# A change to a kernel

A Trainium2 kernel in Tile. Each change is traced through the code before it is run; then its result is given, and at the end why.

## The inputs

From the reference program:

~~~python
D_MODEL = 1024
BATCH = 1
SEQ = 512
DEPTH = 1
CHUNK = 64
CONV_CH = D_MODEL
CONV_WIDTH = 31
SG_WIDTH = D_MODEL
SG_HEADS = 8
SG_HEAD_DIM = SG_WIDTH // SG_HEADS
SG_BLOCK = 128
N_GROUPS = 4
EXPERTS_PER_GROUP = 8
N_EXPERTS = N_GROUPS * EXPERTS_PER_GROUP
TOP_K = 2
D_EXPERT = D_MODEL // 2
EXPERT_BLOCK = 256
IN_COLS = 2 * CONV_CH + 2 * SG_WIDTH + 2 * D_MODEL
EPS = 1e-6
N_HEADS_A = 8
HEAD_DIM_A = 64
N_IDX_HEADS = 16
IDX_DIM = 64
TOPK_MAX = 256
N_HEADS_B = 8
QK_NOPE_DIM = 64
QK_ROPE_DIM = 32
V_DIM_B = 64
Q_LORA = 384
KV_LORA = 256
D_MIX = N_HEADS_A * HEAD_DIM_A + N_HEADS_B * V_DIM_B
D_FF = 2816
ROPE_THETA = 10000.0
Q_BLOCK = 128
PROJ_SIZES = (
    N_HEADS_A * HEAD_DIM_A,
    HEAD_DIM_A,
    HEAD_DIM_A,
    N_IDX_HEADS * IDX_DIM,
    IDX_DIM,
    N_IDX_HEADS,
    Q_LORA,
    KV_LORA,
    QK_ROPE_DIM,
)
D_PROJ = sum(PROJ_SIZES)
_drawn_inputs = setup_inputs
def setup_inputs(seed=0):
    out = dict(first_inputs(seed))
    for name, value in second_inputs(seed + 1).items():
        if name != "x":
            out[name + "_2"] = value
    return out
def setup_inputs(seed=0):
    import zlib
    import numpy as np
    out = dict(_drawn_inputs(seed))
    spreads = {}
    factors = {'conv_ln_g': 2.897,
     'sg_ln_g': 3.708,
     'sg_ln_b': 3.307,
     'b_sg': 4.55,
     'b_router_group': 3.818,
     'b_router_expert': 4.312,
     'g_q_lat_2': 5.801,
     'g_kv_lat_2': 3.269,
     'g_ffn2_2': 3.158}
    for name, (base, spread) in spreads.items():
        noise = np.random.default_rng([zlib.crc32(name.encode()), seed]).standard_normal(out[name].shape)
        drawn = base * np.exp(spread * noise) if base else spread * noise
        out[name] = __import__('jax').numpy.asarray(drawn.astype(out[name].dtype))
    for name, factor in factors.items():
        out[name] = (out[name] * factor).astype(out[name].dtype)
    return out
~~~

## The kernel

This version passes the check below. Parts that the changes do not touch are left out, as marked.

~~~python
import math
from contextlib import ExitStack
import concourse.bass as bass
import concourse.tile as tile
from concourse import mybir
F32 = mybir.dt.float32
F32R = mybir.dt.float32r
I32 = mybir.dt.int32
AF = mybir.ActivationFunctionType
ALU = mybir.AluOpType
AX = mybir.AxisListType.X
DRAM = bass.MemoryType.DRAM
PSUM = bass.MemoryType.PSUM
T, D = 512, 1024
NT = T // 128
ND = D // 128
NE, NG, EG, DE = 32, 4, 8, 512
FF = 2816
NF = FF // 128
CW = 31
EPS = 1e-6
BIG = 1.0e30
TAKEN = -3.0e38
TOPK = 128
CONV_LATER = 2000
FFN_FIRST = 2
VLN_LATER = 150
LN_AT = (1, 4, 5)
OUT_AT = (2, 5, 8, 11)
MOE_LOADS, MOE_FIRST = 12, 16
MOE_MORE = {3: 20, 5: 24, 7: 26}
LAST = 2
NI, HA, HB = 16, 8, 8
IDX_SCALE = (NI * 64) ** -0.5
OOB = 1 << 20
VECS = [("norm_mix_g", 8), ("b_in", 48), ("conv_b", 8), ("conv_ln_g", 8), ("conv_ln_b", 8),
        ("b_conv_out", 8), ("b_sg_out", 8), ("b_out", 8), ("norm_ffn_g", 8), ("norm_final_g", 8),
        ("g_ffn1_2", 8), ("g_mix_2", 8), ("g_ffn2_2", 8), ("g_final_2", 8), ("g_q_lat_2", 3),
        ("g_kv_lat_2", 2), ("conv_w", 8 * CW)]
VOFF, _o = {}, 0
for _n, _w in VECS:
    VOFF[_n] = _o
    _o += _w
NV = _o
C_ID, C_U, C_IE, C_ID32, C_ID4, C_TOK, C_SLOT, NC_ = 0, 128, 256, 288, 320, 324, 328, 456
class Blocks:
    def __init__(self, tiles, n, w=512):
        self.tiles, self.n, self.w, self.per = tiles, n, w, 2048 // w
    def __getitem__(self, k):
        t, j = divmod(k, self.per)
        return self.tiles[t][:, j * self.w:(j + 1) * self.w]
class Stream:
    def __init__(self, net, items, loads, ahead):
        self.net, self.items, self.loads, self.ahead = net, items, loads, ahead
        self.raw, self.q, self.nl, self.ns, self.at = {}, [], 0, 0, 0
    def load(self, n):
        while self.nl < min(n, len(self.items)):
            key, fetch, _ = self.items[self.nl]
            if key not in self.raw:
                self.raw[key] = fetch()
            self.nl += 1
    def split(self, n):
        while self.ns < min(n, len(self.items)):
            self.load(self.ns + 1)
            key, _, view = self.items[self.ns]
            self.q.append(self.net.wtile(view(self.raw[key])))
            self.ns += 1
    def __next__(self):
        self.at += 1
        self.load(self.at + self.loads)
        self.split(self.at + self.ahead)
        return self.q.pop(0)
class Net:
    def __init__(self, tc, ctx, A, out):
# ... lines 75 to 77 left out
        self.const = ec(tc.tile_pool(name="const", bufs=1))
        self.p8 = ec(tc.tile_pool(name="p8", bufs=16))
        self.p4 = ec(tc.tile_pool(name="p4", bufs=4))
        self.p2 = ec(tc.tile_pool(name="p2", bufs=5))
        self.wp = ec(tc.tile_pool(name="wp", bufs=3))
        self.sm = ec(tc.tile_pool(name="sm", bufs=2))
        self.pp = ec(tc.tile_pool(name="pp", bufs=8, space=PSUM))
        self.dr = ec(tc.tile_pool(name="dr", bufs=1, space=DRAM))
        c = self.const
        self.x = c.tile([128, ND, T], F32, name="x")
        for k in range(ND):
            nc.sync.dma_start(self.x[:, k, :], A["x"][:, k, :])
        self.vec = c.tile([128, NV], F32, name="vec")
        nc.scalar.dma_start(self.vec, A["vec"])
        self.cc = c.tile([128, NC_], F32, name="cc")
        nc.scalar.dma_start(self.cc, A["cc"])
        self.ident = self.cc[:, C_ID:C_ID + 128]
        self.ones = c.tile([128, 128], F32, name="ones")
        nc.vector.memset(self.ones, 1.0)
        self.table = self.dr.tile([T * NE, 4], I32, name="table")
        self.hrow = self.dr.tile([T, D], F32, name="hrow")
        self.yrow = self.dr.tile([2 * T, D], F32, name="yrow")
        self.pay = c.tile([128, NT, 2, 4], I32, name="pay")
        self.gsq = c.tile([128, ND, 2], F32, name="gsq")
        nc.vector.memset(self.gsq[:, :, 0:1], 1.0)
        gf = self.vec[:, VOFF["norm_final_g"]:VOFF["norm_final_g"] + ND].rearrange("p (k o) -> p k o", o=1)
        nc.vector.tensor_tensor(self.gsq[:, :, 1:2], gf, gf, op=ALU.mult)
        self.g12 = c.tile([128, ND], F32, name="g12")
        o1, o2 = VOFF["norm_final_g"], VOFF["g_ffn1_2"]
        nc.vector.tensor_tensor(self.g12, self.vec[:, o1:o1 + ND], self.vec[:, o2:o2 + ND], op=ALU.mult)
    def v(self, name, k):
        o = VOFF[name] + k
        return self.vec[:, o:o + 1]
    def t8(self, shape, dt=F32):
        return self.p8.tile(shape, dt, name="t8", tag="t8")
    def t4(self, shape, dt=F32):
        return self.p4.tile(shape, dt, name="t4", tag="t4")
    def t2(self, n=512, dt=F32):
        return self.p2.tile([128, n], dt, name="t2", tag="t2")
    def s(self, name, shape, dt=F32, bufs=None):
        return self.sm.tile(shape, dt, name=name, tag=name, bufs=bufs)
    def keep(self, name, shape, dt=F32):
        return self.ph.tile(shape, dt, name=name, tag=name, bufs=1)
    def phase(self):
        return self.tc.tile_pool(name="ph", bufs=1)
    def ps(self):
        return self.pp.tile([128, 512], F32, name="ps", tag="ps")
    def blocks(self, n, dt=F32, w=512):
        return Blocks([self.t8([128, 2048], dt) for _ in range(-(-n * w // 2048))], n, w)
    def hilo(self, hi, lo, src):
        nc = self.nc
        nc.scalar.copy(hi, src)
        nc.vector.tensor_tensor(lo, src, hi.bitcast(F32), op=ALU.subtract)
    def wtile(self, view):
        shape = list(view.shape)
        wh = self.wp.tile(shape, F32R, name="wh", tag="wh")
        wl = self.wp.tile(shape, F32R, name="wl", tag="wl")
        self.hilo(wh, wl, view)
        return wh, wl
    def stream(self, items, loads=4, ahead=2):
        return Stream(self, items, loads, ahead)
    def load8(self, src):
        def f():
            r = self.t8(list(src.shape))
            self.nc.sync.dma_start(r, src)
            return r
        return f
    def load4(self, src):
        def f():
            r = self.t4(list(src.shape))
            self.nc.sync.dma_start(r, src)
            return r
        return f
    def stat_items(self, name, src, ncol):
        return [((name, m // 2), self.load8(src[m // 2]),
                 (lambda r, h=m % 2: r[:, :, h * 128:h * 128 + 128])) for m in ncol]
    def mm3(self, acc, a, b, first, last):
        mm = self.nc.tensor.matmul
        mm(acc, a[1], b[0], start=first, stop=False)
        mm(acc, a[0], b[1], start=False, stop=False)
        mm(acc, a[0], b[0], start=False, stop=last)
    def rsqrt(self, v, n, nm):
        nc = self.nc
        sq = self.s("rs", [128, 8])[:, :n]
        r0 = self.s("r0", [128, 8])[:, :n]
        t = self.s("rt", [128, 8])[:, :n]
        r = self.s(nm, [128, n])
        nc.scalar.activation(sq, v, AF.Sqrt)
        nc.vector.reciprocal(r0, sq)
        nc.vector.tensor_tensor(t, r0, r0, op=ALU.mult)
        nc.vector.tensor_tensor(t, t, v, op=ALU.mult)
        nc.vector.tensor_scalar(t, t, -0.5, 1.5, op0=ALU.mult, op1=ALU.add)
        nc.vector.tensor_tensor(r, r0, t, op=ALU.mult)
        return r
    def colsum(self, *sqs):
        p = self.ps()
        for i in range(NT):
            for n, sq in enumerate(sqs):
                self.nc.tensor.matmul(p[:, 2 * i:2 * i + 2], sq[:, i * 128:i * 128 + 128],
                                      self.ones[:, 0:2], start=n == 0, stop=n == len(sqs) - 1)
        return p[:, 0:8].rearrange("p (a b) -> p a b", b=2)[:, :, 0]
    def rows(self, r):
        p = self.ps()
        for i in range(NT):
            self.nc.tensor.matmul(p[:, i * 128:i * 128 + 128],
                                  r[:, i:i + 1].to_broadcast([128, 128]), self.ident,
                                  start=True, stop=True)
        return p
    def bcast(self, r, nm):
        o = self.keep(nm, [128, 512])
        self.nc.scalar.copy(o, self.rows(r))
        return o
    def sumsq(self, blocks, n, scale=lambda k: 1.0):
        nc = self.nc
        acc = self.t2()
        for k in range(n):
            t = self.t2() if k else acc
            nc.scalar.activation(t, blocks(k), AF.Square, scale=scale(k))
            if k:
                nc.vector.tensor_tensor(acc, acc, t, op=ALU.add)
        return acc
    def rstd(self, acc, n, nm):
        nc = self.nc
        v = self.s("var", [128, NT])
        nc.vector.tensor_scalar(v, self.colsum(acc), 1.0 / n, EPS, op0=ALU.mult, op1=ALU.add)
        return self.rsqrt(v, NT, nm)
    def norm_first(self, gname, each):
        nc = self.nc
        rbc = self.bcast(self.rms(), "rbc")
        xh, xl = self.blocks(ND, F32R), self.blocks(ND, F32R)
        for k in range(ND):
            t = self.t2()
            nc.vector.scalar_tensor_tensor(t, self.x[:, k, :], self.v(gname, k), rbc,
                                           op0=ALU.mult, op1=ALU.mult)
            self.hilo(xh[k], xl[k], t)
            each(k, xh, xl)
        return xh, xl
    def halves(self, g):
        nc = self.nc
        xh, xl = self.blocks(ND, F32R), self.blocks(ND, F32R)
        for k in range(ND):
            nc.scalar.mul(xh[k], self.x[:, k, :], g(k))
            nc.vector.scalar_tensor_tensor(xl[k], self.x[:, k, :], g(k), xh[k].bitcast(F32),
                                           op0=ALU.mult, op1=ALU.subtract)
        return xh, xl
    def rms(self):
        return self.rstd(self.sumsq(lambda k: self.x[:, k, :], ND), D, "rtok")
    def mixer(self):
        nc, A = self.nc, self.A
        mul, add, sub = ALU.mult, ALU.add, ALU.subtract
        w1 = A["w_in"]
        items = self.stat_items("w1", w1, range(16))
        for c in range(8, 12):
            for h in range(2):
                items.append((("w1", c), self.load8(w1[c]),
                              (lambda r, h=h: r[:, 4 * h:4 * h + 4, :])))
        items += self.stat_items("w1", w1, range(24, 48))
        for nm in ("w_sg_out", "w_conv_out", "w_out"):
            items += self.stat_items(nm, A[nm], range(8))
        st = self.stream(items)
        st.split(3)
        ready = []
        def start(k, xh, xl):
            if k == 0:
                ready.extend((st.q.pop(0), self.ps()) for _ in range(2))
                st.at += 2
            for (wh, wl), acc in ready:
                self.mm3(acc, (wh[:, k], wl[:, k]), (xh[k], xl[k]), k == 0, k == ND - 1)
        xh, xl = self.norm_first("norm_mix_g", start)
        def proj():
            if ready:
                return ready.pop(0)[1]
            wh, wl = next(st)
            acc = self.ps()
            for k in range(ND):
                self.mm3(acc, (wh[:, k], wl[:, k]), (xh[k], xl[k]), k == 0, k == ND - 1)
            return acc
        y = self.blocks(ND)
        sm = self.keep("ysum", [128, 512])
        for c in range(ND):
            a1 = proj()
            a2 = proj()
            if c % 3 == 0:
                gps = self.t8([128, 3, 544])
                nc.gpsimd.memset(gps[:, :, 0:32], 0.0)
            gp = gps[:, c % 3, :]
            t2 = self.t2()
            nc.scalar.activation(t2, a2, AF.Sigmoid, bias=self.v("b_in", 8 + c))
            nc.vector.scalar_tensor_tensor(gp[:, 32:544], a1, self.v("b_in", c), t2, op0=add, op1=mul)
            with self.tc.high_priority(offset=-CONV_LATER):
                for j in range(CW):
                    w = self.v("conv_w", c * CW + j)
                    src = gp[:, 2 + j:2 + j + 512]
                    if j == 0:
                        nc.scalar.activation(y[c], src, AF.Identity, bias=self.v("conv_b", c), scale=w)
                    else:
                        nc.vector.scalar_tensor_tensor(y[c], src, w, y[c], op0=mul, op1=add)
                if c == 1:
                    nc.vector.tensor_tensor(sm, y[0], y[1], op=add)
                elif c > 1:
                    nc.vector.tensor_tensor(sm, sm, y[c], op=add)
        brow = self.t8([128, 2, 1024])
        nc.gpsimd.dma_start(brow[:, 0, :], A["b_v"].partition_broadcast(128))
        nc.gpsimd.dma_start(brow[:, 1, :], A["sg_ln_g"].partition_broadcast(128))
        brow2 = self.t8([128, 2, 1024])
        nc.gpsimd.dma_start(brow2[:, 0, :], A["sg_ln_b"].partition_broadcast(128))
        nc.gpsimd.dma_start(brow2[:, 1, :], A["b_sg"].partition_broadcast(128))
        wsg = self.t8([128, 8, 128])
        nc.gpsimd.dma_start(wsg, A["w_sg"])
        nc.gpsimd.memset(wsg[64:128, :, 0:64], 0.0)
        v2 = [self.t8([128, 2, 1024]) for _ in range(2)]
        V = [v2[i // 2][:, i % 2, :] for i in range(NT)]
        self.clear()
        for c in range(4):
            accs = [self.ps() for _ in range(NT)]
            for h in range(2):
                wh, wl = next(st)
                for i in range(NT):
                    tk = slice(i * 128, i * 128 + 128)
                    for k in range(4):
                        kk = 4 * h + k
                        self.mm3(accs[i][:, 0:256], (xh[kk][:, tk], xl[kk][:, tk]), (wh[:, k], wl[:, k]),
                                 kk == 0, kk == ND - 1)
            for i in range(NT):
                cs = slice(c * 256, c * 256 + 256)
                nc.vector.tensor_tensor(V[i][:, cs], accs[i][:, 0:256], brow[:, 0, cs], op=add)
                nc.scalar.activation(V[i][:, cs], V[i][:, cs], AF.Gelu)
        with self.tc.high_priority(offset=-VLN_LATER):
            self.value_norm(V, brow, brow2)
        u = self.blocks(ND)
        for m in range(ND):
# ... lines 309 to 311 left out
        for h in range(8):
            p = self.ps()
            for n in range(NT):
                nc.tensor.matmul(p[:, n * 128:n * 128 + 128], V[n][:, h * 128:h * 128 + 128],
                                 wsg[:, h, :], start=True, stop=True)
            t = self.t2()
            b = brow2[:, 1, h * 128:h * 128 + 128].rearrange("p (o q) -> p o q", o=1)
# ... lines 319 to 328 left out
        def proj2(rh, rl):
            wh, wl = next(st)
            acc = self.ps()
            for k in range(ND):
                self.mm3(acc, (wh[:, k], wl[:, k]), (rh[k], rl[k]), k == 0, k == ND - 1)
            return acc
        mean = rt = acc = None
        for m in range(ND):
            pacc = proj2(sh, sl)
            nc.vector.scalar_tensor_tensor(gb[m], pacc, self.v("b_sg_out", m), gb[m], op0=add, op1=mul)
            if m == LN_AT[0]:
                mean = self.ps()
                nc.tensor.matmul(mean, self.ones, sm, start=True, stop=True)
                for k in range(ND):
                    nc.vector.scalar_tensor_tensor(y[k], mean, -1.0 / D, y[k], op0=mul, op1=add)
                acc = self.sumsq(lambda k: y[k], ND)
            if m == LN_AT[1]:
                rt = self.rstd(acc, D, "rconv")
# ... lines 347 to 372 left out
    def value_norm(self, V, brow, brow2):
# ... lines 374 to 380 left out
        vr = self.s("var", [128, NT])
        nc.vector.tensor_scalar(vr, mv[:, :, 1], EPS, None, op0=ALU.add)
        r = self.rsqrt(vr, NT, "lnr")
        mr = self.s("lnm", [128, NT])
        nc.vector.scalar_tensor_tensor(mr, mv[:, :, 0], -1.0, r, op0=ALU.mult, op1=ALU.mult)
        for i in range(NT):
            nc.scalar.activation(V[i], V[i], AF.Identity, bias=mr[:, i:i + 1], scale=r[:, i:i + 1])
            nc.vector.tensor_tensor(V[i], V[i], brow[:, 1, :], op=ALU.mult)
            nc.vector.tensor_tensor(V[i], V[i], brow2[:, 0, :], op=ALU.add)
    def slots(self):
        nc = self.nc
        ini = self.t2(T * NE // 128 * 4, I32)
        ini4 = ini.rearrange("p (a c) -> p a c", c=4)
        nc.gpsimd.memset(ini4[:, :, 0:2], OOB)
        nc.gpsimd.memset(ini4[:, :, 2:4], 0)
        nc.gpsimd.dma_start(self.table.rearrange("(p a) c -> p (a c)", p=128), ini)
        tok = self.cc[:, C_TOK:C_TOK + NT].rearrange("p (i o) -> p i o", o=1)
        for j in range(2):
            nc.vector.tensor_copy(self.pay[:, :, j, 0:1], tok)
            nc.vector.tensor_scalar(self.pay[:, :, j, 1:2], tok, float(j * T), None, op0=ALU.add)
    def clear(self):
        z = self.t4([128, D])
        self.nc.gpsimd.memset(z, 0.0)
        for j in range(2 * NT):
            self.nc.gpsimd.dma_start(self.yrow[j * 128:j * 128 + 128, :], z)
    def router(self):
        nc, W = self.nc, NG + NE
        wr = self.t2(ND * W).rearrange("p (k w) -> p k w", k=ND)
        nc.gpsimd.dma_start(wr, self.A["w_router"])
        self.lg = lg = self.ps()
        self.hsq = acc = self.t2()
        self.hrows = rows = [self.t4([128, D]) for _ in range(NT)]
        tp = {}
        def step(k):
            hT = self.t2()
            nc.scalar.mul(hT, self.x[:, k, :], self.v("norm_ffn_g", k))
            t = acc if k == 0 else self.t2()
            nc.scalar.activation(t, self.x[:, k, :], AF.Square)
            if k:
                nc.vector.tensor_tensor(acc, acc, t, op=ALU.add)
            if k % 4 == 0:
                tp.update((i, self.ps()) for i in range(NT))
            for i in range(NT):
                nc.tensor.matmul(lg[:, i * W:i * W + W], hT[:, i * 128:i * 128 + 128], wr[:, k, :],
                                 start=k == 0 and i == 0, stop=k == ND - 1, skip_group_check=True)
            for i in range(NT):
                nc.tensor.transpose(tp[i][:, k % 4 * 128:k % 4 * 128 + 128],
                                    hT[:, i * 128:i * 128 + 128], self.ident)
            if k % 4 == 3:
                h = k // 4
                for i in range(NT):
                    nc.scalar.copy(rows[i][:, h * 512:h * 512 + 512], tp[i])
        return step
    def weights(self, e, ws):
        items = []
        gv, uv, dv = (w.rearrange("(k p) f -> p k f", p=128) for w in ws)
        for kq in range(4):
            for nm, src in (("g", gv), ("u", uv)):
                h = kq // 2
                items.append(((nm, e, h), self.load8(src[:, 4 * h:4 * h + 4, :]),
                              (lambda r, q=kq % 2: r[:, 2 * q:2 * q + 2, :])))
        for k in range(4):
            items.append((("d", e, k // 2), self.load8(dv[:, 2 * (k // 2):2 * (k // 2) + 2, :]),
                          (lambda r, q=k % 2: r[:, q:q + 1, :])))
        return items[0:8], items[8:12]
    def moe_stream(self):
        A = self.A
        self.W3 = (A["w_gate"], A["w_up"], A["w_down"])
        wi = [self.weights(e, [w[e] for w in self.W3]) for e in range(NE)]
        items = list(wi[0][0])
        for e in range(NE):
            items += (wi[e + 1][0] if e + 1 < NE else []) + wi[e][1]
        self.mst = self.stream(items, loads=MOE_LOADS)
        self.mst.load(MOE_FIRST)
    def moe(self):
        nc, A, tc = self.nc, self.A, self.tc
        mul, add, sub = ALU.mult, ALU.add, ALU.subtract
        br = self.keep("br", [128, NG + NE])
        nc.gpsimd.dma_start(br, A["b_router"].partition_broadcast(128))
        W = NG + NE
        lg, rows = self.lg, self.hrows
        rt = self.rstd(self.hsq, D, "rtok")
        L = self.keep("lg", [128, NT, W])
        for i in range(NT):
            nc.vector.scalar_tensor_tensor(L[:, i, :], lg[:, i * W:i * W + W], rt[:, i:i + 1], br,
                                           op0=mul, op1=add)
        hrow, yrow, table, pay = self.hrow, self.yrow, self.table, self.pay
        def small(nm, w, dt=F32):
            return self.keep(nm, [128, NT, w], dt)
        def col(off, w):
            return self.cc[:, off:off + w].rearrange("p (o w) -> p o w", o=1).to_broadcast([128, NT, w])
        def bc(t, w):
            return t.to_broadcast([128, NT, w])
        def red(nm, src, op):
            o = small(nm, 1)
            nc.vector.tensor_reduce(o, src, axis=AX, op=op)
            return o
        def first(nm, src, mx, w, desc):
            e = small(nm, w)
            nc.vector.tensor_tensor(e, src, bc(mx, w), op=ALU.is_equal)
            nc.vector.tensor_tensor(e, e, col(desc, w), op=mul)
            m = red(nm + "m", e, ALU.max)
            nc.vector.tensor_tensor(e, e, bc(m, w), op=ALU.is_equal)
            return e
        G, E = L[:, :, 0:NG], L[:, :, NG:W]
# ... lines 486 to 514 left out
        O = small("O", NE)
        nc.vector.tensor_tensor(O, o1, o2, op=add)
        P = small("P", NE)
# ... lines 518 to 521 left out
        fl = "p i e -> p (i e)"
        nc.tensor.matmul(rk[:, 0:128], self.cc[:, C_U:C_U + 128], O.rearrange(fl), start=True, stop=False)
        nc.tensor.matmul(rk[:, 0:128], self.ones, P.rearrange(fl), start=False, stop=True)
        row = small("row", NE)
        nc.vector.scalar_tensor_tensor(row, rk[:, 0:128].rearrange("p (i e) -> p i e", e=NE), float(NE),
                                       col(C_IE, NE), op0=mul, op1=add)
        sel = self.t2()
        for i in range(NT):
            nc.vector.tensor_scalar(sel[:, i * 128:i * 128 + 128], self.cc[:, C_SLOT:C_SLOT + 128],
                                    row[:, i, 0:1], O[:, i, 0:1], op0=ALU.is_equal, op1=mul)
        xp = [self.ps() for _ in range(2)]
        for k in range(ND):
            for i in range(NT):
                nc.tensor.matmul(xp[k // 4][:, k % 4 * 128:k % 4 * 128 + 128],
                                 rows[i][:, k * 128:k * 128 + 128], sel[:, i * 128:i * 128 + 128],
                                 start=i == 0, stop=i == NT - 1)
        xT = self.t8([128, 2, D], F32R)
# ... lines 539 to 542 left out
        tmp = small("tmp", NE)
        for j, o in enumerate((o1, o2)):
            nc.vector.tensor_tensor(tmp, row, o, op=mul)
            rr = red("rr%d" % j, tmp, ALU.add)
# ... lines 547 to 551 left out
        NR = T * NE
        prev = []
        for i in range(NT):
            for j in range(2):
                ins = nc.gpsimd.indirect_dma_start(
                    table, bass.IndirectOffsetOnAxis(ap=dest[:, i, j:j + 1], axis=0),
                    pay[:, i, j, :], None, bounds_check=NR - 1, oob_is_err=False)
                for q in prev:
                    tc.declare_no_dep(ins.ins, q.ins, reason="distinct rows")
                prev.append(ins)
        cn = self.ps()
        nc.tensor.matmul(cn[:, 0:NE], self.ones, O[:, NT - 1, :], start=True, stop=False)
        nc.tensor.matmul(cn[:, 0:NE], self.ones, P[:, NT - 1, :], start=False, stop=True)
        cm = self.keep("cm", [128, 4])
        nc.vector.tensor_reduce(cm[:, 0:1], cn[:, 0:NE], axis=AX, op=ALU.max)
        nc.vector.tensor_scalar(cm[:, 1:2], cm[:, 0:1], 128.5, 1.0, op0=ALU.is_gt, op1=add)
        for q in (256.5, 384.5):
            nc.vector.tensor_scalar(cm[:, 2:3], cm[:, 0:1], q, None, op0=ALU.is_gt)
            nc.vector.tensor_tensor(cm[:, 1:2], cm[:, 1:2], cm[:, 2:3], op=add)
        rounds = self.keep("rounds", [128, 1], I32)
        tab = self.keep("tab", [128, NE, 4], I32)
        trow = table.rearrange("(r e) c -> r (e c)", e=NE)
        nc.gpsimd.dma_start(tab.rearrange("p e c -> p (e c)"), trow[0:128, :])
        xts = [self.t8([128, D]) for b in range(2)]
        for b in range(2):
            nc.gpsimd.memset(xts[b], 0.0)
        st = self.mst
        a = self.expert_up(st, xT, tab[:, 0, :])
        for e in range(NE):
            aT = self.expert_tr(a)
            if e + 1 < NE:
                xT = self.expert_x(xts[(e + 1) % 2], tab[:, e + 1, :], hrow)
                a = self.expert_up(st, xT, tab[:, e + 1, :])
            if e == NE - LAST:
                ys = []
                for i in range(NT):
                    ya = self.t8([128, 2, D])
                    nc.gpsimd.dma_start(ya, yrow.rearrange("(j i p) d -> i p j d", j=2, p=128)[i])
                    ys.append(ya)
            y = self.expert_down(st, aT, tab[:, e, :])
            if e < NE - LAST:
                nc.gpsimd.indirect_dma_start(yrow, bass.IndirectOffsetOnAxis(ap=tab[:, e, 1:2], axis=0), y, None,
                                             bounds_check=2 * T - 1, oob_is_err=False)
            else:
                self.expert_add(y, tab[:, e, :])
            if e == NE - LAST:
                for i, ya in enumerate(ys):
                    self.add_rows(i, ya)
        self.fst = self.ffn_stream(A["w1_gate"], A["w1_up"], A["w1_down"])
        self.fst.load(FFN_FIRST)
        tc.keep_in_program_order(nc.vector.tensor_copy(rounds, cm[:, 1:2]))
        nr = nc.values_load(rounds[0:1, 0:1], min_val=1, max_val=NT)
        with tc.For_i(1, nr, 1) as b:
            with tc.For_i(0, NE, 1) as e:
                tb = self.keep("tabx", [128, 4], I32)
                nc.sync.dma_start(tb, trow[bass.ds(b * 128, 128), bass.ds(e * 4, 4)])
                ws = [w[bass.ds(e, 1)].rearrange("o k f -> (o k) f") for w in self.W3]
                st = self.stream(sum(self.weights(0, ws), []))
                aT = self.expert_tr(self.expert_up(st, self.expert_x(xts[0], tb, hrow), tb))
                self.expert_add(self.expert_down(st, aT, tb), tb)
    def add_rows(self, i, ya):
        nc = self.nc
        nc.vector.tensor_tensor(ya[:, 0], ya[:, 0], ya[:, 1], op=ALU.add)
        for h in range(2):
            p = self.ps()
            for k in range(4):
                nc.tensor.transpose(p[:, k * 128:k * 128 + 128],
                                    ya[:, 0, (4 * h + k) * 128:(4 * h + k) * 128 + 128], self.ident)
            xs = self.x[:, 4 * h:4 * h + 4, i * 128:i * 128 + 128]
            nc.vector.tensor_tensor(xs, xs, p.rearrange("p (k t) -> p k t", t=128), op=ALU.add)
    def expert_add(self, y, tab):
        nc = self.nc
        tok = self.s("tokf", [128, 1])
        nc.vector.tensor_scalar(tok, tab[:, 0:1], float(NE), -4.0 * 128 * NE, op0=ALU.mult, op1=ALU.add)
        off = self.s("toff", [128, NT])
        nc.vector.tensor_scalar(off, self.cc[:, C_ID4:C_ID4 + NT], 128.0 * NE, tok, op0=ALU.mult, op1=ALU.add)
        sel = self.t2(512, F32R)
        for i in range(NT):
            nc.vector.tensor_scalar(sel[:, i * 128:i * 128 + 128], self.cc[:, C_SLOT:C_SLOT + 128],
                                    off[:, i:i + 1], None, op0=ALU.is_equal)
        yT = self.t8([128, 2, D], F32R)
        self.hilo(yT[:, 0], yT[:, 1], y)
        for k in range(ND):
            p = self.ps()
            for j in (1, 0):
                nc.tensor.matmul(p, yT[:, j, k * 128:k * 128 + 128], sel, start=j == 1, stop=j == 0)
            nc.vector.tensor_tensor(self.x[:, k, :], self.x[:, k, :], p, op=ALU.add)
    def expert_x(self, xt, tab, hrow):
        nc = self.nc
        nc.gpsimd.indirect_dma_start(xt, None, hrow, bass.IndirectOffsetOnAxis(ap=tab[:, 0:1], axis=0),
                                     bounds_check=T - 1, oob_is_err=False)
        xT = self.t8([128, 2, D], F32R)
        for h in range(2):
            p = self.ps()
            for k in range(4):
                nc.tensor.transpose(p[:, k * 128:k * 128 + 128],
                                    xt[:, (4 * h + k) * 128:(4 * h + k) * 128 + 128], self.ident)
            hs = slice(h * 512, h * 512 + 512)
            self.hilo(xT[:, 0, hs], xT[:, 1, hs], p)
        return xT
    def expert_up(self, st, xT, tab):
        nc = self.nc
        r = tab.bitcast(F32)[:, 3:4]
        pg, pu = self.ps(), self.ps()
        for kq in range(4):
            gw, uw = next(st), next(st)
            for acc, (wh, wl) in ((pg, gw), (pu, uw)):
                for q in range(2):
                    k = 2 * kq + q
                    ks = slice(k * 128, k * 128 + 128)
                    self.mm3(acc, (xT[:, 0, ks], xT[:, 1, ks]), (wh[:, q], wl[:, q]), k == 0, k == ND - 1)
        sg = self.t2()
        nc.scalar.activation(sg, pg, AF.Silu, scale=r)
        a = self.t2()
        nc.vector.scalar_tensor_tensor(a, pu, r, sg, op0=ALU.mult, op1=ALU.mult)
        return a
    def expert_tr(self, a):
        nc = self.nc
        p = self.ps()
        for k in range(4):
            nc.tensor.transpose(p[:, k * 128:k * 128 + 128], a[:, k * 128:k * 128 + 128], self.ident)
        aT = self.t4([128, 2, 512], F32R)
        self.hilo(aT[:, 0], aT[:, 1], p)
        return aT
    def expert_down(self, st, aT, tab):
        nc = self.nc
        tf = tab.bitcast(F32)
        py = [self.ps(), self.ps()]
        for k in range(4):
            wh, wl = next(st)
            ks = slice(k * 128, k * 128 + 128)
            for h in range(2):
                hs = slice(h * 512, h * 512 + 512)
                self.mm3(py[h], (aT[:, 0, ks], aT[:, 1, ks]), (wh[:, 0, hs], wl[:, 0, hs]), k == 0, k == 3)
        y = self.t4([128, D])
        for h in range(2):
            nc.scalar.mul(y[:, h * 512:h * 512 + 512], py[h], tf[:, 2:3])
        return y
    def rms2(self):
        nc = self.nc
        p = self.ps()
        for k in range(ND):
            sq = self.t2()
            nc.scalar.activation(sq, self.x[:, k, :], AF.Square)
            for i in range(NT):
                nc.tensor.matmul(p[:, 2 * i:2 * i + 2], sq[:, i * 128:i * 128 + 128], self.gsq[:, k, :],
                                 start=k == 0 and i == 0, stop=k == ND - 1, skip_group_check=True)
        p2 = p[:, 0:8].rearrange("p (a b) -> p a b", b=2)
        v = self.s("var", [128, NT])
        nc.vector.tensor_scalar(v, p2[:, :, 0], 1.0 / D, EPS, op0=ALU.mult, op1=ALU.add)
        r1 = self.rsqrt(v, NT, "rtok")
        v = self.s("var2", [128, NT])
        nc.vector.scalar_tensor_tensor(v, p2[:, :, 1], 1.0 / D, r1, op0=ALU.mult, op1=ALU.mult)
        nc.vector.tensor_tensor(v, v, r1, op=ALU.mult)
        nc.vector.tensor_scalar(v, v, EPS, None, op0=ALU.add)
        r2 = self.rsqrt(v, NT, "rtok2")
        nc.vector.tensor_tensor(r2, r2, r1, op=ALU.mult)
        return r1, r2
    def rms2_rows(self, rs):
        rbc = self.bcast(rs[1], "rbc")
        b1 = self.rows(rs[0])
        for k in range(ND):
            xk = self.x[:, k, :]
            self.nc.vector.scalar_tensor_tensor(xk, xk, self.v("norm_final_g", k), b1, op0=ALU.mult, op1=ALU.mult)
        return rbc
    KC = [(0, 8), (8, 8), (16, 6)]
    def ffn_stream(self, wg, wu, wd):
        items = []
        for m in range(NF):
            for nm, w in (("g", wg), ("u", wu)):
                items.append(((nm, m), self.load4(w[m]), (lambda r: r)))
        items += [(("d", m2, j), self.load8(wd[m2][:, k0:k0 + n, :]),
                   (lambda r, h=h: r[:, :, h * 128:h * 128 + 128]))
                  for m2 in range(4) for j, (k0, n) in enumerate(self.KC) for h in range(2)]
        return self.stream(items)
    def ffn(self, st, g, rms, rows):
        nc = self.nc
        mul, add = ALU.mult, ALU.add
        st.split(2)
        xh, xl = self.halves(g)
        ab, pairs, rbc = [], {}, None
        for m in range(NF):
            pairs[m] = []
            for j in range(2):
                wh, wl = next(st)
                acc = self.ps()
                for k in range(ND):
                    self.mm3(acc, (wh[:, k], wl[:, k]), (xh[k], xl[k]), k == 0, k == ND - 1)
                pairs[m].append(acc)
            if m == 1:
                r = rms()
            if m == 2:
                rbc = rows(r)
            for q in (list(pairs) if rbc is not None else []):
                accs = pairs.pop(q)
                if q % 2 == 0:
                    ab.append(self.t8([128, 2, 2, 512], F32R))
                t = self.t2()
                nc.vector.tensor_tensor(t, accs[0], rbc, op=mul)
# ... lines 751 to 755 left out
        for m2 in range(4):
            accs = [self.ps(), self.ps()]
            for k0, n in self.KC:
                for h in range(2):
                    wh, wl = next(st)
                    for k in range(n):
                        kk = k0 + k
# ... lines 763 to 765 left out
            for h in range(2):
                xm = self.x[:, 2 * m2 + h, :]
                nc.vector.scalar_tensor_tensor(xm, accs[h], 0.5, xm, op0=mul, op1=add)
    def rope_rows(self, acc, tab, n):
        nc = self.nc
        a, b = self.t2(), self.t2()
        nc.vector.tensor_tensor(a[0:n], acc[0:n], tab[0:n], op=ALU.mult)
        nc.vector.tensor_tensor(b[0:n], acc[n:2 * n], tab[n:2 * n], op=ALU.mult)
        return a, b
    def attention(self):
        nc, A = self.nc, self.A
        mul, add, sub = ALU.mult, ALU.add, ALU.subtract
        def tok_items(nm, w, c):
            return [((nm, c), self.load8(w[c]), (lambda r, h=h: r[:, 4 * h:4 * h + 4, :])) for h in range(2)]
        wf, wqi, wqa = A["w_f"], A["w_qi"], A["w_qa"]
        items = self.stat_items("wf", wf, [0])
# ... lines 782 to 784 left out
        for c in range(2):
            items += tok_items("qa", wqa, c)
        st = self.stream(items)
        st.split(2)
        xh, xl = self.halves(lambda k: self.v("g_mix_2", k))
        ct = self.t8([128, 4, 512])
        nc.scalar.dma_start(ct[:, 0:3], A["ct"])
# ... lines 792 to 795 left out
        def proj():
            wh, wl = next(st)
            acc = self.ps()
            for k in range(ND):
                self.mm3(acc, (wh[:, k], wl[:, k]), (xh[k], xl[k]), k == 0, k == ND - 1)
            return acc
        def key(acc):
            a, b = self.rope_rows(acc, ktab, 64)
            r = self.t2()
            nc.vector.tensor_tensor(r[0:64], a[0:64], b[0:64], op=add)
            nc.vector.tensor_tensor(r[64:128], a[0:64], b[0:64], op=add)
            k = self.t4([128, 2, 512], F32R)
            self.hilo(k[:, 0], k[:, 1], r)
            return k
        def project(tiles, n):
            accs = {i: self.ps() for i in tiles}
            for h in range(2):
                wh, wl = next(st)
                for i in tiles:
                    tk = slice(i * 128, i * 128 + 128)
                    for k in range(4):
                        kk = 4 * h + k
                        self.mm3(accs[i][:, 0:n], (xh[kk][:, tk], xl[kk][:, tk]), (wh[:, k], wl[:, k]),
                                 kk == 0, kk == ND - 1)
            return accs
        def rotate(accs):
            m = len(accs)
            tp = [self.ps(), self.ps()]
            q = self.t8([128, 4, m * 128], F32R)
            for j, (i, acc) in enumerate(accs.items()):
                t = self.t2()
                a, b = t[:, 0:256], t[:, 256:512]
                def tab(o):
                    return t3[:, i, 32 * o:32 * o + 32].rearrange("p (o d) -> p o d", o=1)
                c8 = "p (h d) -> p h d"
# ... lines 831 to 840 left out
            A, B = slice(0, 64), slice(64, 128)
# ... lines 842 to 845 left out
        def dots(p, q, h, js, k, e):
            mm = nc.tensor.matmul
            mm(p, q[:, h, js], k[:, 1, 0:e], start=True, stop=False)
            mm(p, q[:, h, js], k[:, 0, 0:e], start=False, stop=True)
# ... lines 850 to 865 left out
        def rotate_qi(c):
            for i in later:
                nc.scalar.mul(wb[:, i, 4 * c:4 * c + 4], accs[c][i][:, 256:260], rti[:, i:i + 1])
            qi[c] = rotate(accs.pop(c))
# ... lines 870 to 920 left out
        def latent_rstd(ss, n, gname):
            v = self.s("var", [128, NT])
            nc.vector.tensor_scalar(v, self.colsum(ss), 1.0 / (128 * n), None, op0=mul)
            nc.vector.tensor_tensor(v, v, rt, op=mul)
            nc.vector.tensor_tensor(v, v, rt, op=mul)
            nc.vector.tensor_scalar(v, v, EPS, None, op0=add)
            r = self.rsqrt(v, NT, "rl" + gname)
            nc.vector.tensor_tensor(r, r, rt, op=mul)
            return r
        lqh, lql, sq = latent(3, "g_q_lat_2")
# ... lines 931 to 961 left out
        def mix_tile(j):
            if j in mh:
                return mh[j], ml[j]
            t = self.t8([128, 2, 2, 512], F32R)
            for q in range(2):
                mh[j + q], ml[j + q] = t[:, 0, q], t[:, 1, q]
            return mh[j], ml[j]
# ... lines 969 to 990 left out
            def score(p, i):
                tk = slice(i * 128, i * 128 + 128)
                e = 128 * (i + 1)
                self.mm3(p, (qk[0:96, 0, tk], qk[0:96, 1, tk]), (qk[0:96, 2, 0:e], qk[0:96, 3, 0:e]), True, True)
            return score, lambda s: Vm[:, s, h * 64:h * 64 + 64]
        def choose(r):
            for i in later:
                w = sc[:, i - 1, 0:128 * (i + 1)]
                m8 = self.s("m8_%d" % i, [128, 8])
                nc.vector.max(m8, w)
                nc.vector.match_replace(w, m8, w, TAKEN)
        def dsa_head(h):
            def score(p, i):
                dots(p, qa[h // 4], h % 4, slice(i * 128, i * 128 + 128), ka, 128 * (i + 1))
            return score, lambda s: Va[:, s, :]
# ... lines 1006 to 1014 left out
        def project_out(j, cs):
            ws = [next(st3) for c in cs]
            accs = [self.ps() for m in range(2 * len(cs))]
            for n, k in enumerate(ks[j]):
                for m, acc in enumerate(accs):
                    (wh, wl), o = ws[m // 2], slice(m % 2 * 128, m % 2 * 128 + 128)
                    self.mm3(acc, (wh[:, n, o], wl[:, n, o]), (mh[k], ml[k]), n == 0, n == 3)
            for m, acc in enumerate(accs):
                xm = self.x[:, 2 * cs[0] + m, :]
                nc.vector.tensor_tensor(xm, acc, xm, op=add)
# ... lines 1025 to 1035 left out
    PO = [0, 128, 384, 768]
    SO = [0, 512, 896, 1152]
    def head_scores(self, score, bias, scale, rs):
# ... lines 1039 to 1041 left out
        P = self.t8([128, 1280])
# ... lines 1043 to 1045 left out
        def part(i):
            return P[:, self.PO[i]:self.PO[i] + 128 * (i + 1)]
# ... lines 1048 to 1061 left out
        tb = [self.ps() for _ in range(3)]
# ... lines 1063 to 1089 left out
    def heads(self, kind, lag=2):
        P, V, S, R = {}, {}, {}, {}
# ... lines 1092 to 1103 left out
    def finish(self):
        nc = self.nc
        acc = self.sumsq(lambda k: self.x[:, k, :], ND)
        rbc = self.bcast(self.rstd(acc, D, "rtok"), "rbc")
        for k in range(ND):
            o = self.t2()
            nc.vector.scalar_tensor_tensor(o, self.x[:, k, :], self.v("g_final_2", k), rbc,
                                           op0=ALU.mult, op1=ALU.mult)
            nc.sync.dma_start(self.out[k * 128:k * 128 + 128, :], o)
    def dump(self):
        for k in range(ND):
            self.nc.sync.dma_start(self.out[k * 128:k * 128 + 128, :], self.x[:, k, :])
def layout(inputs):
# ... lines 1117 to 1119 left out
    def chunks(w, n):
        K, M = w.shape
        return np.ascontiguousarray(w.reshape(K // 128, 128, M // n, n).transpose(2, 1, 0, 3))
    def cols(v):
        return v.reshape(-1, 128).T
    A = {}
    A["x"] = np.ascontiguousarray(g["x"].T.reshape(ND, 128, T).transpose(1, 0, 2))
    vec = [(g[n].reshape(CW, ND, 128).transpose(2, 1, 0).reshape(128, -1) if n == "conv_w" else cols(g[n]))
           for n, _ in VECS]
# ... lines 1129 to 1139 left out
    a1, a2, u, v, gl = w[:, 0:1024], w[:, 1024:2048], w[:, 2048:3072], w[:, 3072:4096], w[:, 4096:]
# ... lines 1141 to 1158 left out
    def swap(m):
        h = m.shape[1] // 2
        return np.concatenate([m[:, h:], m[:, :h]], axis=1)
# ... lines 1162 to 1173 left out
    def rope(dim):
        inv = np.float32(10000.0) ** (-np.arange(0, dim, 2, dtype=np.float32) / np.float32(dim))
        ang = pos[:, None] * inv[None, :]
        return np.cos(ang), np.sin(ang)
# ... lines 1178 to 1189 left out
def program(tc, ctx, A, out):
    n = Net(tc, ctx, A, out)
    def ffn2():
        n.ffn(n.ffn_stream(A["w2_gate"], A["w2_up"], A["w2_down"]), lambda k: n.v("g_ffn2_2", k),
              n.rms, lambda r: n.bcast(r, "rbc"))
    def ffn1():
        n.ffn(n.fst, lambda k: n.g12[:, k:k + 1], n.rms2, n.rms2_rows)
    for f in (n.mixer, n.moe, ffn1, n.attention, ffn2, n.finish):
        with n.phase() as n.ph:
            f()
def kernel(**inputs):
# ... lines 1201 to 1205 left out
    A = {k[3:]: nc.dram_tensor(k, v.shape, mybir.dt.from_np(v.dtype), kind="ExternalInput").ap()
         for k, v in arrays.items()}
    out = nc.dram_tensor("out_0", (D, T), F32, kind="ExternalOutput").ap()
# ... lines 1209 to 1213 left out
~~~

## The check

Each version is built for the chip and then run in the instruction-level simulator with its race detector on. The run must end, and the outputs must be finite and agree with the reference within bounds. A version can fail by a data race, a semaphore race, a deadlock, NaN or inf, wrong values, a read of memory that it has not written, or a refusal by the build. The simulator fills memory that was never written with NaN and refuses most reads of bytes that still belong to an earlier tile. Tile gives a tile its slot at its first write; tiles of one tag take their slots in the order in which the code first writes them, while other ready work may be reordered; a deadlock over slots is found when the kernel is built. The race detector takes semaphore waits and drains, with what follows from them, as order. Queue order serves between TensorE's matmuls and transposes, except in the row-tile case below; on another engine it does not order a compute instruction's write after an earlier compute instruction's read, whatever the distance. It also counts as data races, when nothing orders them, two engines on one PSUM bank and 32-partition quadrant, reads included; two matmuls from different row tiles of one tiling mode into one bank and quadrant; and two Pool instructions in which different Q7 cores both read or both write the same 16 partitions, the cores being counted from each operand's start partition. A wait on an engine's compute instruction covers its earlier compute instructions. Most reads of SBUF or PSUM bytes last written under another tensor's name are refused, padding included.

## Change 1, to the kernel above

~~~diff
--- before.py
+++ after.py
@@ -98,10 +98,6 @@
         self.hrow = self.dr.tile([T, D], F32, name="hrow")
         self.yrow = self.dr.tile([2 * T, D], F32, name="yrow")
         self.pay = c.tile([128, NT, 2, 4], I32, name="pay")
-        self.gsq = c.tile([128, ND, 2], F32, name="gsq")
-        nc.vector.memset(self.gsq[:, :, 0:1], 1.0)
-        gf = self.vec[:, VOFF["norm_final_g"]:VOFF["norm_final_g"] + ND].rearrange("p (k o) -> p k o", o=1)
-        nc.vector.tensor_tensor(self.gsq[:, :, 1:2], gf, gf, op=ALU.mult)
         self.g12 = c.tile([128, ND], F32, name="g12")
         o1, o2 = VOFF["norm_final_g"], VOFF["g_ffn1_2"]
         nc.vector.tensor_tensor(self.g12, self.vec[:, o1:o1 + ND], self.vec[:, o2:o2 + ND], op=ALU.mult)
@@ -255,6 +251,7 @@
         y = self.blocks(ND)
         sm = self.keep("ysum", [128, 512])
         for c in range(ND):
+            self.clear(c)
             a1 = proj()
             a2 = proj()
             if c % 3 == 0:
@@ -287,7 +284,6 @@
         nc.gpsimd.memset(wsg[64:128, :, 0:64], 0.0)
         v2 = [self.t8([128, 2, 1024]) for _ in range(2)]
         V = [v2[i // 2][:, i % 2, :] for i in range(NT)]
-        self.clear()
         for c in range(4):
             accs = [self.ps() for _ in range(NT)]
             for h in range(2):
@@ -398,11 +394,11 @@
         for j in range(2):
             nc.vector.tensor_copy(self.pay[:, :, j, 0:1], tok)
             nc.vector.tensor_scalar(self.pay[:, :, j, 1:2], tok, float(j * T), None, op0=ALU.add)
-    def clear(self):
-        z = self.t4([128, D])
-        self.nc.gpsimd.memset(z, 0.0)
-        for j in range(2 * NT):
-            self.nc.gpsimd.dma_start(self.yrow[j * 128:j * 128 + 128, :], z)
+    def clear(self, j):
+        if j == 0:
+            self.zero = self.t4([128, D])
+            self.nc.gpsimd.memset(self.zero, 0.0)
+        self.tc.keep_in_program_order(self.nc.sync.dma_start(self.yrow[j * 128:j * 128 + 128, :], self.zero))
     def router(self):
         nc, W = self.nc, NG + NE
         wr = self.t2(ND * W).rearrange("p (k w) -> p k w", k=ND)
@@ -577,12 +573,13 @@
             nc.gpsimd.memset(xts[b], 0.0)
         st = self.mst
         a = self.expert_up(st, xT, tab[:, 0, :])
+        last = []
         for e in range(NE):
             aT = self.expert_tr(a)
             if e + 1 < NE:
                 xT = self.expert_x(xts[(e + 1) % 2], tab[:, e + 1, :], hrow)
                 a = self.expert_up(st, xT, tab[:, e + 1, :])
-            if e == NE - LAST:
+            if e == NE - 2:
                 ys = []
                 for i in range(NT):
                     ya = self.t8([128, 2, D])
@@ -593,12 +590,12 @@
                 nc.gpsimd.indirect_dma_start(yrow, bass.IndirectOffsetOnAxis(ap=tab[:, e, 1:2], axis=0), y, None,
                                              bounds_check=2 * T - 1, oob_is_err=False)
             else:
-                self.expert_add(y, tab[:, e, :])
-            if e == NE - LAST:
-                for i, ya in enumerate(ys):
-                    self.add_rows(i, ya)
+                last.append(self.expert_rows(y, tab[:, e, :]))
         self.fst = self.ffn_stream(A["w1_gate"], A["w1_up"], A["w1_down"])
         self.fst.load(FFN_FIRST)
+        self.fst.split(1)
+        self.add_rows(ys)
+        self.add_experts(last)
         tc.keep_in_program_order(nc.vector.tensor_copy(rounds, cm[:, 1:2]))
         nr = nc.values_load(rounds[0:1, 0:1], min_val=1, max_val=NT)
         with tc.For_i(1, nr, 1) as b:
@@ -606,20 +603,22 @@
                 tb = self.keep("tabx", [128, 4], I32)
                 nc.sync.dma_start(tb, trow[bass.ds(b * 128, 128), bass.ds(e * 4, 4)])
                 ws = [w[bass.ds(e, 1)].rearrange("o k f -> (o k) f") for w in self.W3]
-                st = self.stream(sum(self.weights(0, ws), []))
+                st = self.stream(sum(self.weights(0, ws), []), ahead=0)
                 aT = self.expert_tr(self.expert_up(st, self.expert_x(xts[0], tb, hrow), tb))
-                self.expert_add(self.expert_down(st, aT, tb), tb)
-    def add_rows(self, i, ya):
-        nc = self.nc
-        nc.vector.tensor_tensor(ya[:, 0], ya[:, 0], ya[:, 1], op=ALU.add)
-        for h in range(2):
-            p = self.ps()
-            for k in range(4):
-                nc.tensor.transpose(p[:, k * 128:k * 128 + 128],
-                                    ya[:, 0, (4 * h + k) * 128:(4 * h + k) * 128 + 128], self.ident)
-            xs = self.x[:, 4 * h:4 * h + 4, i * 128:i * 128 + 128]
-            nc.vector.tensor_tensor(xs, xs, p.rearrange("p (k t) -> p k t", t=128), op=ALU.add)
-    def expert_add(self, y, tab):
+                self.add_experts([self.expert_rows(self.expert_down(st, aT, tb), tb)])
+    def add_rows(self, ys):
+        nc = self.nc
+        for ya in ys:
+            self.tc.keep_in_program_order(nc.vector.tensor_tensor(ya[:, 0], ya[:, 0], ya[:, 1], op=ALU.add))
+        for i, ya in enumerate(ys):
+            for h in range(2):
+                p = self.ps()
+                for k in range(4):
+                    nc.tensor.transpose(p[:, k * 128:k * 128 + 128],
+                                        ya[:, 0, (4 * h + k) * 128:(4 * h + k) * 128 + 128], self.ident)
+                xs = self.x[:, 4 * h:4 * h + 4, i * 128:i * 128 + 128]
+                nc.vector.tensor_tensor(xs, xs, p.rearrange("p (k t) -> p k t", t=128), op=ALU.add)
+    def expert_rows(self, y, tab):
         nc = self.nc
         tok = self.s("tokf", [128, 1])
         nc.vector.tensor_scalar(tok, tab[:, 0:1], float(NE), -4.0 * 128 * NE, op0=ALU.mult, op1=ALU.add)
@@ -631,10 +630,15 @@
                                     off[:, i:i + 1], None, op0=ALU.is_equal)
         yT = self.t8([128, 2, D], F32R)
         self.hilo(yT[:, 0], yT[:, 1], y)
+        return yT, sel
+    def add_experts(self, ys):
+        nc = self.nc
+        n = 2 * len(ys)
         for k in range(ND):
             p = self.ps()
-            for j in (1, 0):
-                nc.tensor.matmul(p, yT[:, j, k * 128:k * 128 + 128], sel, start=j == 1, stop=j == 0)
+            for j in range(n):
+                yT, sel = ys[j // 2]
+                nc.tensor.matmul(p, yT[:, 1 - j % 2, k * 128:k * 128 + 128], sel, start=j == 0, stop=j == n - 1)
             nc.vector.tensor_tensor(self.x[:, k, :], self.x[:, k, :], p, op=ALU.add)
     def expert_x(self, xt, tab, hrow):
         nc = self.nc
@@ -689,19 +693,13 @@
         return y
     def rms2(self):
         nc = self.nc
-        p = self.ps()
-        for k in range(ND):
-            sq = self.t2()
-            nc.scalar.activation(sq, self.x[:, k, :], AF.Square)
-            for i in range(NT):
-                nc.tensor.matmul(p[:, 2 * i:2 * i + 2], sq[:, i * 128:i * 128 + 128], self.gsq[:, k, :],
-                                 start=k == 0 and i == 0, stop=k == ND - 1, skip_group_check=True)
-        p2 = p[:, 0:8].rearrange("p (a b) -> p a b", b=2)
+        a1 = self.sumsq(lambda k: self.x[:, k, :], ND)
+        a2 = self.sumsq(lambda k: self.x[:, k, :], ND, lambda k: self.v("norm_final_g", k))
         v = self.s("var", [128, NT])
-        nc.vector.tensor_scalar(v, p2[:, :, 0], 1.0 / D, EPS, op0=ALU.mult, op1=ALU.add)
+        nc.vector.tensor_scalar(v, self.colsum(a1), 1.0 / D, EPS, op0=ALU.mult, op1=ALU.add)
         r1 = self.rsqrt(v, NT, "rtok")
         v = self.s("var2", [128, NT])
-        nc.vector.scalar_tensor_tensor(v, p2[:, :, 1], 1.0 / D, r1, op0=ALU.mult, op1=ALU.mult)
+        nc.vector.scalar_tensor_tensor(v, self.colsum(a2), 1.0 / D, r1, op0=ALU.mult, op1=ALU.mult)
         nc.vector.tensor_tensor(v, v, r1, op=ALU.mult)
         nc.vector.tensor_scalar(v, v, EPS, None, op0=ALU.add)
         r2 = self.rsqrt(v, NT, "rtok2")
~~~

### Trace

1. The hunks in order.
- `__init__`: const tile `gsq` and its two VectorE writes go.
- `mixer`: `self.clear(c)` enters the conv loop, c = 0..7; the later `self.clear()` goes.
- `clear(j)`: one t4 tile `self.zero`, GpSimd memset at j = 0, one `yrow` block per call on the sync queue under `keep_in_program_order`.
- `moe`: `ys` loads at `NE - 2`; experts 30 and 31 collect `(yT, sel)` in `last`; `fst.split(1)` (tags wh, wl), `add_rows(ys)` and `add_experts(last)` follow the loop.
- Dynamic loop: the stream gets `ahead=0`; `add_experts` takes one pair.
- `add_rows` does all adds first; `expert_add` splits into `expert_rows` (t2, t8) and `add_experts` (tag ps).
- `rms2`: two `sumsq` (t2) and two `colsum` (ps) replace the `gsq` matmuls.

2. Is `gsq` still read? Its only printed reader was the old `rms2` matmul, removed in the same diff. `g12` keeps its write. No other instruction depended on the removed pair.

3. Coverage of `yrow`. The old loop ran `2 * NT` = 8 blocks; the new one runs `ND` = 8. j = 0 writes rows 0:128, j = 4 rows 512:640, j = 7 rows 896:1024 = 2T. Source and destination are fp32, so the copy is plain; the Trainium skill, "DMA: Bandwidth & Descriptors", ties cast and accumulate to GpSimd but not a plain copy, which makes the sync queue legal. The scatters on GpSimd write the same tile `yrow` later, a write-after-write that Tile tracks with semaphores. The `declare_no_dep` lines concern `table` only.

4. Does `self.zero` block tag t4 (4 slots)? It is written at c = 0 and released after DMA j = 7. The next printed t4 tiles are the four `hrows`, first written by `nc.scalar.copy(rows[i]...)` in the router step. The call site of `router` is left out. `step(k)` reads `self.x` after the output projection, which depends on all conv chunks, so DMA 7 precedes it in program order. On the sync queue the clear DMAs sit among the `load8` weight loads; DMA 7 needs only the memset and the loads ahead of it, which program order already satisfies. No cycle forms.

5. Index of the `ys` loads. `LAST = 2`, so `NE - 2` = 30 is the old value. Scatters run for e = 0..29, all traced before the loads at e = 30. `ys` and `last` are defined before use, with 4 and 2 entries.

6. Tag t2 (5 slots) at the loop's end. e = 30: `expert_up` for 31 writes sg and a; then `sel30` is written and now lives until `add_experts`. e = 31: `expert_tr(a)` releases a; `sel31` is written. Peak is a31 plus sel30, then sel30 plus sel31. `self.hsq` is last read by `rstd` at the start of `moe`, the routing `sel` by the `xp` matmuls. Two or three of five are in use.

7. Tag t8 (16 slots). Does holding `ys` and `yT` longer starve the weight loads? The items number 8 + 31·12 + 4 = 384. Each expert has 6 raw keys: g and u times two halves, and d times two. The tail order is up31, down30, down31. With `loads=12`, entry to up31 (at = 369) loads through item 381: up31's 4 raws, down30's 2, down31's first, with down29's raws already split. Live then: xts 2, xT31 1, raws 7, total 10. The four `ya` are written after up31 in program order, when the four up raws, xT31 and `xts[1]` are spent: 1 + 4 + 4 raws = 9, plus yT30 = 10. At e = 31: `xts[0]` 1, ya 4, yT30, yT31, at most 2 raws = 9. Even with up31's tiles all still live, 2 + 1 + 8 + 4 + 1 = 16 fits. `MOE_MORE` is used in left-out lines; its keys 3, 5, 7 and values to 26 point at early items only, and the tail count does not rest on them.

8. Tag t4 after the loop. aT31 is released by down31, y30 and y31 by their `hilo`. `fst.load(2)` writes two raws; `split(1)` consumes the first, which leaves one live across the dynamic loop. Inside the loop aT and y take two more: 3 of 4, one less than before.

9. Tags wh and wl (`wp`, bufs=3). `fst.split(1)` writes one pair that is read only in `ffn`, after the dynamic loop, so two slots per tag remain inside it. With `ahead=0`, `__next__` splits up to `at` only. First call: at = 1, ns goes to 1, pop returns item 0. In `expert_up`, `gw, uw = next(st), next(st)` holds two pairs at once: 1 + 2 = 3. Trip kq = 1 asks for item 2, whose slot frees when the `pg` matmuls of kq = 0 finish; those need only gw, xT and a bank. Item 3 frees on the `pu` matmuls of kq = 0. On ScalarE and VectorE the hilo of item 2 stands behind those of items 0 and 1, so nothing needed is queued after a stalled write. Trip kq = 3 repeats this; `expert_down` holds one pair at a time over at = 9..12. The count meets the limit exactly and does not pass it.

10. The split itself stands behind down31's pairs, which the `py` matmuls release without any later work. In `ffn`, `st.split(2)` finds ns = 1 and adds item 1; the first `next` splits to 3 and pops item 0, so item order is unchanged.

11. `add_experts` flags. n = 4: j = 0 takes lo of pair 0 with start, j = 1 hi of pair 0, j = 2 lo of pair 1, j = 3 hi with stop. One group covers a whole 512-column bank. By the Trainium skill, "PSUM — Partial Sum Buffer", the first matmul clears the bits and later ones accumulate; no second start falls in that bank. n = 2 gives lo then hi, as the old `(1, 0)`. Both operands are F32R, written by `hilo` and the `is_equal` lines. `tokf` and `toff` are consumed within `expert_rows`. The final add has one PSUM input.

12. `add_rows`. The four adds read `ya` from their DMAs; the transposes and `xs` adds are unchanged. Pinned in program order, the adds follow `fst.split(1)`'s VectorE subtract, which depends on a raw load, on ScalarE's copy and on the slots that down31's pairs release. All updates of `self.x` are sums, so only rounding order moves.

13. `rms2` values. Old column 1 was Σ x²·g²; the new a2 sums Square(g·x) over k, and `colsum` sums over partitions with `ones[:, 0:2]`: the same quantity. `scale` is a [128, 1] fp32 column of `vec`, a legal pointer operand of ACTIVATE. Each `colsum` matmul is its own start/stop group on disjoint columns, so nothing accumulates across cleared bits.

14. `rms2` slots. t2: a1, a2 and one rolling t make 3 of 5; halves uses t8. PSUM at m = 1: pairs 0 and 1 hold 4 banks, the two colsum tiles 2 more. At m = 2: 6 banks, plus one for `bcast` and one for `b1` = 8, the colsum tiles having been released by their `tensor_scalar` and `scalar_tensor_tensor` reads. `rms2_rows` writes `x` only after r1 and r2, hence after both `sumsq` reads.

15. Weighing. No slot count exceeds its pool, every moved read has a prior writer, and the values match. The riskiest new access is the wh/wl pair held across the dynamic loop, where a fourth live pair would deadlock at build; `ahead=0` closes it at three. A residual doubt is the left-out router call site against `self.zero`. The forecast is a pass.

Verdict before the run: it passes the check (chance of passing: 80 in 100).

### Result

The version deadlocked.

~~~text
DeadlockException: Deadlock detected!
Tile wh_9197 (needed by I-9145, BassTileLoopBlock from kernel.py::601) is waiting for a slot of tag 'wh' (without tag= or offset=, a tile's tag is its name) of pool 'wp' (bufs=3); only 1 of that tag's slots is held (by wh_9026), but this control-flow block can't start until as many are free as its body uses.
If the tiles on a line above must be live at the same time, raise bufs= for their tag or give some of them another tag.
  line 1207, in kernel: with tile.TileContext(nc) as tc, ExitStack() as ctx:
~~~

## Trying a fix

The message says that the loop block cannot start: it waits for tag `wh` of pool `wp` with `bufs=3`, of which one slot is held by `wh_9026`. The added `self.fst.split(1)` writes one `wh`/`wl` pair before `tc.For_i`, and only `ffn`, after the loop, reads it. The body writes 12 such pairs, 8 in `expert_up` and 4 in `expert_down`. With one slot held only two are free, so the body evidently needs all three; `ahead=0` lowers what is live at once, not that need. The loop waits for the slot and its reader comes after the loop. One repair is to leave no pair held at loop entry. A fourth buffer would cost 8 KiB per partition and the 12-pair body might claim it too; deleting the early split is the direct cure, since `ffn` calls `st.split(2)` itself.

~~~diff
--- before.py
+++ after.py
@@ -594,5 +594,4 @@
         self.fst = self.ffn_stream(A["w1_gate"], A["w1_up"], A["w1_down"])
         self.fst.load(FFN_FIRST)
-        self.fst.split(1)
         self.add_rows(ys)
         self.add_experts(last)
~~~

All three slots of both `wh` and `wl` can then be free at the loop, once `down31` has used its pairs. The two raw tiles of `fst.load(FFN_FIRST)` stay in tag `t4`, as in the passing version, and the body's `aT` and `y` fill the other two of four. `ffn` splits items 0 and 1 in unchanged order. What remains is a fault hidden behind the build failure, in the clears on the sync queue, the longer-lived `t8` tiles or the new `rms2`; their counts fit. Chance of passing: 84 in 100.

The patched version passed the check.

The run confirms that with no `wh` or `wl` pair held at loop entry the block gets its slots; the patched version was not run on a chip. The patch cures the fault and adds no order. It gives up one part of the change, the split of the first FFN weights ahead of `add_rows`. Whether a fourth buffer would have served, no run tested. No other printed place needs mending.

## Why change 1 failed

The deciding rule comes from the message: a control-flow block starts only when as many slots of a tag are free as its body uses for tiles first written in it. The kernel before the change kept to it, for it carried no `wh` tile across the loop. It carried the two t4 raws of `fst.load(FFN_FIRST)`, and the body has only two t4 tiles, `aT` and `y`, for 4 slots. No program was produced, although the body's matmuls need only two pairs at once.

On a chip. The build stops while the instructions are being ordered, so no program exists and nothing reaches a chip.

The trace in hindsight. Step 9 found the place and closed it wrongly: "holds two pairs at once: 1 + 2 = 3" and "The count meets the limit exactly and does not pass it." The sum is right as a peak of live tiles. The step assumed, unchecked, that a `tc.For_i` body takes slots tile by tile as unrolled code does. Step 15 repeated this: "`ahead=0` closes it at three". The failing version had `ahead=0` and deadlocked all the same.

The kernel before the change entered the loop with no `wh` slot pinned, so its pass gave no support for running the body on two. The question belonged at loop entry, not per trip.

The doubt over `self.zero` was no fault: the patched version keeps those lines and passes.

To carry over. When a change writes a tile before a control-flow block such as `tc.For_i` and needs it only after the block, compare that tag's free slots at the block's entry with the slots its body uses in turn, not with the body's peak of live tiles. Here 12 body tiles on a 3-slot tag left no room for one held tile.
